# A change to a kernel

A Trainium2 kernel in raw Bass. Each change is traced through the code before it is run; then its result is given, and at the end why.

## The inputs

From the reference program:

~~~python
D_MODEL = 1024
BATCH = 1
SEQ = 512
DEPTH = 1
CHUNK = 64
EPS = 1e-6
A_HEADS = 8
A_KV_HEADS = 2
A_HEAD_DIM = 64
A_GROUP = A_HEADS // A_KV_HEADS
A_WINDOW = 128
A_WINDOW_CHUNKS = A_WINDOW // CHUNK
REL_BUCKETS = 32
REL_MAX_DIST = 128
B_HEADS = 4
B_KEY_DIM = 128
B_VAL_DIM = 128
B_CONV = 4
B_CONV_CH = 2 * B_HEADS * B_KEY_DIM + B_HEADS * B_VAL_DIM
MEM_LEN = 256
X_HEADS = 4
X_HEAD_DIM = 128
N_GROUPS = 4
EXPERTS_PER_GROUP = 8
N_EXPERTS = N_GROUPS * EXPERTS_PER_GROUP
TOP_K_IN_GROUP = 2
D_EXPERT = 256
IN_SIZES = (A_HEADS * A_HEAD_DIM, A_KV_HEADS * A_HEAD_DIM, A_KV_HEADS * A_HEAD_DIM,
            B_HEADS * B_KEY_DIM, B_HEADS * B_KEY_DIM, B_HEADS * B_VAL_DIM, B_HEADS * B_VAL_DIM,
            B_HEADS, B_HEADS, D_MODEL, D_MODEL)
IN_COLS = sum(IN_SIZES)
kernel_name = "hybrid_swa_gdn_hmoe_block"
~~~

The reference program's inputs, by name, type and shape:

~~~text
x: float32 [1, 512, 1024]
mem: float32 [1, 256, 1024]
rel_bias_table: float32 [32, 8]
norm_mix_g: float32 [1, 1024]
w_in: float32 [1, 1024, 4872]
a_sink: float32 [1, 8]
b_conv_w: float32 [1, 4, 1536]
b_A_log: float32 [1, 4]
b_dt_bias: float32 [1, 4]
b_norm_g: float32 [1, 128]
w_up_a: float32 [1, 512, 1024]
w_up_b: float32 [1, 512, 1024]
w_out: float32 [1, 1024, 1024]
norm_x_g: float32 [1, 1024]
norm_mem_g: float32 [1, 1024]
w_cq: float32 [1, 1024, 512]
w_ck: float32 [1, 1024, 512]
w_cv: float32 [1, 1024, 512]
w_co: float32 [1, 512, 1024]
norm_ffn_g: float32 [1, 1024]
w_group_router: float32 [1, 1024, 4]
b_group_router: float32 [1, 4]
w_expert_router: float32 [1, 1024, 32]
b_expert_router: float32 [1, 32]
w_exp_gate: float32 [1, 32, 1024, 256]
w_exp_up: float32 [1, 32, 1024, 256]
w_exp_down: float32 [1, 32, 256, 1024]
norm_final_g: float32 [1024]
~~~

## The kernel

This version passes the check below. Parts that the changes do not touch are left out, as marked.

~~~python
from contextlib import ExitStack
import numpy as np
# ... lines 3 to 8 stand in the diff
AX = mybir.AxisListType.X
P = 128
T = 512
NT = T // P
D = 1024
KD = D // P
EPS = 1e-6
A_HEADS, A_DIM, WIN = 8, 64, 64
A_KEYS = 3 * WIN
BIAS_W = 192
B_HEADS = 4
X_HEADS = 4
MEM = 256
NM = MEM // P
BUCKETS = 32
EXPERTS, GROUPS, PER_GROUP, FE = 32, 4, 8, 256
CAP = 64
ROUNDS = T // CAP
ROUND_SLOTS = CAP * EXPERTS
SLOTS = T * EXPERTS
PAD_TOKEN = 1 << 20
LEVELS = [1, 2, 4, 8, 16, 32, 64]
BANKS = 8
# ... lines 32 to 38 stand in the diff
BIG = 1e30
C_AQ, C_AK, C_BQ, C_BZ, C_AB, C_GA, C_GB = 0, 512, 768, 2304, 2816, 2824, 3848
K_ID, K_INCL, K_STRICT, K_ONES, K_M1T, K_LEVEL = 0, 1, 2, 3, 4, 5
# ... lines 42 to 73 left out
def job_order():
    jobs = [("vec",)] + [("hT", "mix", t, q) for t in range(NT) for q in range(2)]
    jobs += [("conv", 0)]
    for i in range(1, 12):
        if i == 4:
            jobs.append(("bias",))
        jobs.append(("conv", i))
# ... lines 81 to 87 stand in the diff
            out += [(kind, a), (kind, b)]
        for n in range(1, len(LEVELS)):
            out += [("P", a, n), ("P", b, n)]
# ... lines 91 to 107 left out
    for k, job in enumerate(delta):
        jobs.append(job)
        while n < len(other) and n * len(delta) < (k + 1) * len(other):
            jobs.append(other[n])
            n += 1
# ... lines 113 to 119 stand in the diff
    jobs += [("cq", h) for h in range(X_HEADS)]
    jobs += [job for stage, t in [("xs", 0), ("xs", 1), ("xp", 0), ("xs", 2), ("xv", 0), ("xp", 1), ("xs", 3), ("xv", 1),
                                  ("xp", 2), ("co", 0), ("xv", 2), ("xp", 3), ("co", 1), ("xv", 3), ("co", 2)]
             for job in ([(stage, t)] if stage == "xv" else [(stage, t, 0), (stage, t, 1)])]
    ffn = [[("hT", "ffn", t, q) for q in range(2)] for t in range(NT)]
    jobs += ffn[0] + [("rt", 0), ("co", 3, 0)] + ffn[1] + [("co", 3, 1), ("rt", 1)] + ffn[2] + [("rt", 2)]
# ... lines 126 to 132 stand in the diff
    k = job[0]
    if k == "conv":
        return [("w_in", C_BQ + 256 * (job[1] // 2))]
    if k == "z":
        return [("w_in", C_BZ + 256 * job[1])]
    if k == "aq":
        return [("w_in", C_AQ), ("w_in", C_AQ + 256)]
    if k in ("ak", "av"):
        return [("w_in", C_AK)]
    if k == "ga":
        return [("w_in", C_GA + 256 * (job[1] // 2))]
    if k == "gb":
        return [("w_in", C_GB + 256 * (job[1] // 2))]
    if k in ("ua", "ub"):
        return [(k, 512 * (job[1] // 4))]
    if k == "wo":
        return [("wo", 256 * job[1])]
    if k == "ck":
        return [("ck", 256 * job[1])]
    if k == "cv":
        return [("cv", 0), ("cv", 256)]
    if k == "cq":
        return [("cq", 256 * (job[1] // 2))]
    if k == "co":
        return [("co", 512 * job[2])]
    return []
def program(nc, x, mem, rel_bias_table, norm_mix_g, w_in, a_sink, b_conv_w, b_A_log, b_dt_bias, b_norm_g,
# ... lines 160 to 162 left out
    jobs = job_order()
    at = {job: n for n, job in enumerate(jobs)}
    nth = {}
    for who in ("act", "dve"):
        for n, job in enumerate(j for j in jobs if emptied_by(j) == who):
            nth[job] = n + 1
    softmax_at = {jobs[at[("pt", t, 0)] - SOFTMAX_LEAD]: t for t in range(NT)}
    norm_at = {jobs[at[("ty", c)] - NORM_LEAD]: c for c in (0, 2)}
    chunks, last_use = [], {}
    for job in jobs:
        for c in chunks_of(job):
            if c not in last_use:
# ... lines 175 to 180 stand in the diff
    y_rows = nc.dram_tensor("y_rows", (ROUND_SLOTS, D), F32, kind="Internal").ap()
    y_more = nc.dram_tensor("y_more", (SLOTS - ROUND_SLOTS, D), F32, kind="Internal").ap()
    with ExitStack() as ctx:
        def sb(name, shape, dt=F32):
            return ctx.enter_context(nc.sbuf_tensor(name, shape, dt))
        def sem(name):
            return ctx.enter_context(nc.semaphore(name))
        bank = ctx.enter_context(nc.psum_tensor("bank", [P, BANKS, 512], F32))
        xres = sb("xres", [P, NT, D])
        hT = sb("hT", [P, KD, T])
        mT = hT
        rows = sb("rows", [P, 2, D])
        ring = sb("ring", [P, RING, CHUNK_W])
        cst = sb("cst", [P, K_ALL])
        ids = sb("ids", [P, NT], I32)
# ... lines 196 to 202 stand in the diff
                a = buf[:, top[0]:top[0] + words]
                top[0] += words
                assert top[0] <= limit, top[0]
                return a.rearrange(pattern, **kw) if pattern else a
            return cut
        cut = cutter(arena, arena_words)
# ... lines 209 to 211 left out
        zs = cut(NT * T, "p (i h d) -> p i h d", i=NT, h=B_HEADS)
        aqT = cut(4 * T, "p (i t) -> p i t", i=4)
        yaT = aqT
# ... lines 215 to 221 stand in the diff
        work = {}
        for name in ("e", "x", "a", "at", "xt", "bgk", "kd", "bv", "aqk", "w"):
            work[name] = cut(2 * T, "p (b h l) -> p b h l", b=2, h=B_HEADS)
        work["p"] = work["e"]
        u_sb = cut(T, "p (h l) -> p h l", h=B_HEADS)
# ... lines 227 to 243 stand in the diff
        gated = rt[:, 0:P]
        hid = gated
        gate_th = gated
        hidT = rt[:, P:2 * P]
        ysb = rows[:, :, :].rearrange("p t (b n) -> p (t b) n", n=512)[:, 0:DEEP]
        cut = cutter(tiny, 768)
# ... lines 250 to 256 left out
        squares, var, rstd, newton = cut(20), cut(32), cut(32), cut(32)
# ... lines 258 to 262 left out
        cut = cutter(rt, 1280)
# ... lines 264 to 270 left out
        before = cut(160, "p (t e) -> p t e", t=NT + 1)
# ... lines 272 to 288 left out
        first_in = sem("first_in")
        small_in = sem("small_in")
# ... lines 291 to 296 stand in the diff
        rstd_ready = sem("rstd_ready")
        rows_ready = sem("rows_ready")
# ... lines 299 to 320 left out
        merged_ready = sem("merged_ready")
# ... lines 322 to 325 left out
        pad_out, listed, idx_in = sem("pad_out"), sem("listed"), sem("idx_in")
        xg_clear = sem("xg_clear")
        w_loaded = [sem(f"w_loaded{b}") for b in range(UNROLL)]
        idx_set, gathering, turning, loading = sem("idx_set"), sem("gathering"), sem("turning"), sem("loading")
        gathered = [sem(f"gathered{b}") for b in range(UNROLL)]
# ... lines 331 to 342 left out
        def steps(eng, own):
# ... lines 344 to 350 left out
            def after(ins, s=own):
                ins.then_inc(s, 1)
                eng.wait_ge(s, count(s))
            def tell(s):
                eng.sem_inc(s, 1)
                count(s)
            return after, mark, tell, counted
        def job_done(eng, job):
            eng.wait_ge(done, at[job] + 1)
        def job_empty(eng, job):
# ... lines 361 to 366 stand in the diff
            _, n, tp = job
            return zs[:, 2 * tp:2 * tp + 2, 2 * n:2 * n + 2, :].rearrange("p t h d -> p t (h d)")
        def scores_of(t):
            n = A_KEYS if t else P
# ... lines 371 to 374 left out
        HALF = P // 2
# ... lines 376 to 379 left out
        first = [
# ... lines 381 to 403 left out
        def chunk_source(c, lo):
            kind, c0 = c
# ... lines 406 to 410 left out
        def expert_parts(b):
            w = arena[:, b * EW:(b + 1) * EW] if b < UNROLL - 1 else ring[:, :, :].rearrange("p r w -> p (r w)")
            return [w[:, 0:KD * FE].rearrange("p (k f) -> p k f", k=KD),
                    w[:, KD * FE:2 * KD * FE].rearrange("p (k f) -> p k f", k=KD),
                    w[:, 2 * KD * FE:EW].rearrange("p (k n) -> p k n", k=2)]
        def expert_sources(e):
            pick = bass.ds(e, 1) if not isinstance(e, int) else slice(e, e + 1)
            return [w_exp_gate[0, pick].rearrange("o (p k) f -> (o p) k f", k=KD),
                    w_exp_up[0, pick].rearrange("o (p k) f -> (o p) k f", k=KD),
                    w_exp_down[0, pick].rearrange("o (k p) n -> (o p) k n", p=P)]
        @block.sync
# ... lines 422 to 431 stand in the diff
                if n == RING - 1:
# ... lines 433 to 476 stand in the diff
                parts, sources = expert_parts(b), expert_sources(i * UNROLL + b)
                sp.wait_ge(w_loaded[(b - 2) % UNROLL], i * 48 + (48 if b >= 2 else 0))
                sp.sem_inc(loading, 1)
                sp.wait_ge(gu_done, i * UNROLL + (b + 1 - UNROLL))
                for n in range(2):
                    sp.dma_start(parts[n], sources[n]).then_inc(w_loaded[b], 16)
                sp.wait_ge(down_done, i * UNROLL + (b + 1 - UNROLL))
                sp.dma_start(parts[2], sources[2]).then_inc(w_loaded[b], 16)
# ... lines 485 to 490 left out
            with sp.If(most > CAP):
                sp.wait_ge(down_done, EXPERTS)
                for r, e, n in rounds(sp):
                    sp.wait_ge(more_down, n + 1)
                    sp.dma_start(idx_all[0:CAP, :], slot_token.rearrange("(s e) o -> s (e o)", e=EXPERTS)[bass.ds(r * CAP, CAP), :]).then_inc(more_idx_in, 16)
                    for part, src in zip(expert_parts(UNROLL - 1), expert_sources(e)):
                        sp.dma_start(part, src).then_inc(more_w, 16)
            for t in range(NT):
                sp.wait_ge(fin_ready, t + 1)
                sp.dma_start(out[0, t * P:(t + 1) * P, :], xres[:, t, :]).then_inc(out_done, 16)
            sp.wait_ge(out_done, 16 * NT)
# ... lines 502 to 512 stand in the diff
                    for ch in (norm_at[job], norm_at[job] + 1):
                        o_c = o_sb[:, ch % 2]
# ... lines 515 to 546 left out
            pool.wait_ge(pad_out, 16)
# ... lines 548 to 557 left out
            def gather(i, count):
                for b in range(count):
                    if not isinstance(i, int) or i * UNROLL + b >= DEEP:
                        pool.wait_ge(turned, i * UNROLL + (b + 1 - DEEP))
                    col = idx_all[0:CAP, i * UNROLL + b:i * UNROLL + b + 1] if isinstance(i, int) else idx_all[0:CAP, bass.ds(i * UNROLL + b, 1)]
                    pool.tensor_copy(idx[b][0:CAP, :], col).then_inc(idx_set, 1)
                    pool.wait_ge(idx_set, i * UNROLL + b + 1)
# ... lines 565 to 572 left out
            def pick(table, slots, bound, sems):
                for t in range(NT):
                    for j in range(2):
                        pool.indirect_dma_start(out=arena[:, (2 * t + j) * D:(2 * t + j + 1) * D], out_offset=None, in_=table,
                                                in_offset=bass.IndirectOffsetOnAxis(ap=slots[j][:, t:t + 1], axis=0),
                                                bounds_check=bound, oob_is_err=False).then_inc(sems[2 * t + j], 16)
# ... lines 579 to 596 left out
        def _(pe):
            def chunk_here(c):
                pe.wait_ge(chunk_in[place[c] % RING], 32 * (place[c] // RING + 1))
            def sums(o, pairs):
# ... lines 601 to 613 stand in the diff
                    return pe.transpose(o[:, 0:n], vec_rows[0:n, :], ident[0:n, 0:n])
                if k == "bias":
                    return sums(o[0:A_HEADS, 0:BIAS_W], [(table[0:BUCKETS, :], cst[0:BUCKETS, K_BUCKET:K_BUCKET + BIAS_W])])
                if k == "hT":
                    _, phase, t, q = job
                    if phase == "ffn":
                        pe.wait_ge(hrow_ready, t + 1)
                    else:
                        pe.wait_ge(rows_ready, NORM_TILES[phase] + t + 1)
# ... lines 623 to 636 stand in the diff
                        pe.wait_ge(small_in, SMALL)
                    pe.wait_ge(sq_ready, i + 1)
                    for t in range(NT):
                        ins = sums(o[:, t:t + 1], [(conv_sq[:, i % 2, t * P:(t + 1) * P], const(K_ONES)[:, 0:1])])
                    return ins
                if k == "ab":
                    for t in range(NT):
                        ins = sums(o[:, 8 * t:8 * t + 8], [(hT[:, kk, t * P:(t + 1) * P], w_ab[:, kk, :]) for kk in range(KD)])
                    return ins
# ... lines 646 to 652 stand in the diff
                    sums(o[:, 0:16], [(const(K_INCL), g_tok)])
                    return sums(o[:, 16:32], [(const(K_ONES), g_tok)])
                if k == "aq":
                    j = job[1]
                    for kk in range(KD):
                        for v, c in enumerate(chunks_of(job)):
                            ins = pe.matmul(o[HALF * v:HALF * v + HALF, :], wide(c)[:, kk, 64 * j:64 * j + 64], hT[:, kk, :],
                                            start=(kk == 0), stop=(kk == KD - 1))
# ... lines 661 to 667 stand in the diff
                    if t == 0 and g == 0:
                        for need in (("aq", 3), ("ak",)):
                            job_empty(pe, need)
                    v, n = g // 2, A_KEYS if t else P
                    first = t * P - WIN if t else 0
# ... lines 673 to 688 left out
                if k == "pv":
# ... lines 690 to 692 left out
                    for v in range(2):
                        pairs = [(av[:, t, HALF * v:HALF * v + HALF], pt_own[:, 4 * v:4 * v + 4, :])]
# ... lines 695 to 698 left out
                if k in ("G", "kk", "qk", "tA", "tk", "tAT", "tv", "w", "u", "o1", "o2", "S", "ty", "P", "XP", "PX"):
# ... lines 700 to 708 left out
                    for s, v in waits.get(k, []):
# ... lines 710 to 724 left out
                    for h in range(B_HEADS):
                        pairs = {
# ... lines 727 to 738 left out
                        turn = {"tA": lambda: w["x"][:, h], "tAT": lambda: w["a"][:, h], "tk": lambda: qkv[:, 4 + h, tok],
                                "tv": lambda: qkv[:, 8 + h, tok], "ty": lambda: zs[:, c, h]}
                        if k in turn:
                            ins = pe.transpose(oh4[:, h], turn[k](), ident)
                        else:
# ... lines 744 to 761 stand in the diff
                    for i in range(2):
                        ins = sums(o[:, MEM * i:MEM * i + MEM], [(wide(chunks_of(job)[0])[:, kk, P * i:P * i + P], memT[:, kk, :]) for kk in range(KD)])
                    return ins
                if k == "cv":
                    m = job[1]
                    for i, c in enumerate(chunks_of(job)):
                        ins = sums(o[:, 256 * i:256 * i + 256], [(memT[:, kk, m * P:(m + 1) * P], wide(c)[:, kk, :]) for kk in range(KD)])
# ... lines 769 to 776 stand in the diff
                    for i in range(2):
                        h = 2 * hp + i
                        ins = sums(o[:, MEM * i:MEM * i + MEM], [(cqT[:, h, t * P:(t + 1) * P], ckT[:, h, :])])
                    return ins
                if k == "xp":
                    _, t, hp = job
# ... lines 783 to 787 left out
                if k == "xv":
                    t = job[1]
                    job_empty(pe, ("xp", t, 1))
                    for h in range(X_HEADS):
                        ins = sums(oh4[:, h], [(cv[:, m, h * P:(h + 1) * P], probT[t % 2][:, h, m, :]) for m in range(NM)])
                    return ins
# ... lines 794 to 800 stand in the diff
                    return sums(o[:, 0:36], [(hT[:, kk, t * P:(t + 1) * P], w_rt[:, kk, :]) for kk in range(KD)])
                if k == "pos":
# ... lines 803 to 815 left out
            def turn(b, s):
                pe.sem_inc(turning, 1)
                for kk in range(KD):
                    src = xg[:, b % DEEP, :].rearrange("p (d k) -> p k d", k=KD)[:, kk, :]
# ... lines 820 to 840 left out
            def expert(i, b, turn_next):
                e1 = i * UNROLL + b + 1
                pe.wait_ge(w_loaded[b], 48 * i + 48)
# ... lines 844 to 873 left out
        def _(act):
            after, _, _, _ = steps(act, step["act"])
            def copy(o, i, s, scale=1.0):
# ... lines 877 to 899 stand in the diff
                e = emptied["act"]
                if k == "o2":
# ... lines 902 to 907 left out
                if k == "bias":
                    act.wait_ge(biasf_ready, 1)
                    act.dma_start(bias_rows, bias_f[0:A_HEADS, :].rearrange("p (o c) -> p o c", o=1).to_broadcast([A_HEADS, WIN, BIAS_W])).then_inc(bias_out, 16)
                    act.wait_ge(bias_out, 16)
                    act.wait_ge(bias_clear, 1)
                    for lo in (0, WIN):
                        src = bass.AP(tensor=bias_rows.tensor, offset=bias_rows.offset + WIN - 1,
                                      ap=[[BIAS_W - 1, WIN], [WIN * BIAS_W, A_HEADS], [1, 2 * WIN]])
                        act.dma_start(bias[lo:lo + WIN, :, lo:lo + 2 * WIN], src).then_inc(bias_in, 16)
# ... lines 917 to 970 left out
                if k == "tAT":
                    copy(work["at"][:, c % 2], oh4, e)
                if k == "w":
                    copy(work["w"][:, c % 2], oh4, e, scale=-1.0)
                if k == "u":
# ... lines 976 to 981 stand in the diff
                    norm_rows("mem", NM, lambda t: rows[:, t, :])
                if k == "ck":
                    copy(ckT[:, 2 * c:2 * c + 2, :], o.rearrange("p (h m) -> p h m", h=2), e)
                if k == "cv":
                    copy(cv[:, c, :], o, e)
                if k == "wo" and job[1:] == (3, 1):
                    act.wait_ge(res_ready, 1)
                    job_done(act, ("hT", "mem", NM - 1, 1))
                    norm_rows("x", NT, lambda t: xres[:, t, :])
                if k == "cq":
                    copy(cqT[:, c, :], o, e)
                if k == "xs":
                    _, t, hp = job
# ... lines 995 to 1002 stand in the diff
                                                   scale=float(P) ** -0.5, accum_out=stat[:, 8 + h:9 + h])
                        after(ins, e if i else step["act"])
                if k == "xp":
                    if job[1] >= 2 and c == 0:
# ... lines 1007 to 1019 stand in the diff
                if k == "rt" and c == NT - 1:
                    act.wait_ge(grp_ready, 1)
# ... lines 1022 to 1027 left out
            def act_experts(i, count):
                for b in range(count):
# ... lines 1030 to 1033 left out
                    act.wait_ge(y_out[y], i * (32 * UNROLL // DEEP) + 32 * (b // DEEP) + 32)
                    nc.scalar.activation(ysb[:, y, :], bank[:, 4 + b % 2, :], ACT.Copy).then_inc(y_sb, 1)
                    act.wait_ge(y_sb, e1 + 2)
                    for half in range(2):
                        dst = y_rows.rearrange("(s e) n -> s e n", e=EXPERTS)[0:CAP, bass.ds(i * UNROLL + b, 1), 512 * half:512 * half + 512]
                        act.dma_start(dst.rearrange("s o n -> s (o n)"), ysb[CAP * half:CAP * half + CAP, y, :]).then_inc(y_out[y], 16)
# ... lines 1040 to 1045 left out
            with act.If(most > CAP):
# ... lines 1047 to 1050 left out
                for r, e, n in rounds(act):
# ... lines 1052 to 1057 left out
                    for half in range(2):
                        dst = y_more.rearrange("(s e) n -> s e n", e=EXPERTS)[bass.ds(r * CAP - CAP, CAP), bass.ds(e, 1), 512 * half:512 * half + 512]
                        act.dma_start(dst.rearrange("s o n -> s (o n)"), ysb[CAP * half:CAP * half + CAP, 0, :]).then_inc(more_out, 16)
# ... lines 1061 to 1066 left out
        def _(dve):
# ... lines 1068 to 1078 left out
            def rms(base, n, s=None):
                dve.wait_ge(squared, base + n)
# ... lines 1081 to 1084 left out
            def tap(i, s):
                n = 3 * KD + 12 * (3 - s) + i
                return cols[:, n:n + 1]
# ... lines 1088 to 1093 stand in the diff
                mine = emptied_by(job) == "dve"
                if job in norm_at:
                    ch = norm_at[job]
                    job_empty(dve, ("o2", ch + 1))
# ... lines 1098 to 1112 left out
                if k == "bias":
                    after(nc.vector.tensor_copy(bias_f[0:A_HEADS, :], o[0:A_HEADS, 0:BIAS_W]), biasf_ready)
                    tell(e)
                if k == "hT" and mine:
# ... lines 1117 to 1122 stand in the diff
                    for s in range(1, 4):
                        ins = stt(out=y[:, s:T], in0=o[:, 0:T - s], scalar=tap(c, s), in1=y[:, s:T], op0=ALU.mult, op1=ALU.add)
                        if s < 3:
# ... lines 1126 to 1194 left out
                if k in ("kk", "qk"):
                    b, dst, dec = c % 2, *(("x", "a") if k == "kk" else ("aqk", "e"))
                    dve.wait_ge(dec_ready, 2 * c + (1 if k == "kk" else 2))
# ... lines 1198 to 1238 left out
                if k in ("ua", "ub"):
                    job_empty(dve, ("g" + k[1], c))
                    g = (gate_a if k == "ua" else gate_b)[:, c, :]
                    if k == "ua" and c == 0:
                        job_done(dve, ("gb", 7))
                    if k == "ua":
                        after(stt(out=mT[:, c, :], in0=g, scalar=1.0, in1=o, op0=ALU.add, op1=ALU.mult), e)
                    else:
# ... lines 1247 to 1252 stand in the diff
                    after(stt(out=xs, in0=o.rearrange("p (t c) -> p t c", t=2), scalar=0.5, in1=xs, op0=ALU.mult, op1=ALU.add), e)
                    if (q, tp) == (3, 1):
# ... lines 1255 to 1260 stand in the diff
                    _, t, hp = job
                    job_done(dve, job)
                    nm = stat[:, 4 + 2 * hp:6 + 2 * hp]
# ... lines 1264 to 1270 left out
                if k == "co":
                    _, t, n = job
                    xs = xres[:, t, 512 * n:512 * n + 512]
# ... lines 1274 to 1281 left out
                            job_done(dve, ("hT", "ffn", tile - 2, 1))
# ... lines 1283 to 1331 left out
            def dve_experts(i, count):
                for b in range(count):
                    e1 = i * UNROLL + b + 1
                    dve.wait_ge(turned, e1)
                    nc.vector.tensor_copy(xgT[:, b % 2, :, :], bank[:, 0, :].rearrange("p (k s) -> p k s", k=KD)).then_inc(turned_sb, 1)
# ... lines 1337 to 1347 left out
            with dve.If(most > CAP):
                for r, e, n in rounds(dve):
                    dve.wait_ge(more_turned, n + 1)
                    nc.vector.tensor_copy(xgT[:, 0, :, :], bank[:, 0, :].rearrange("p (k s) -> p k s", k=KD)).then_inc(more_turned_sb, 1)
# ... lines 1352 to 1391 left out
~~~

## The check

Each version is built for the chip and then run in the instruction-level simulator with its race detector on. The run must end, and the outputs must be finite and agree with the reference within bounds. A version can fail by a data race, a semaphore race, a deadlock, NaN or inf, wrong values, a read of memory that it has not written, or a refusal by the build. The simulator fills memory that was never written with NaN and refuses most reads of bytes that still belong to an earlier tile.

## Change 1, to the kernel above

~~~diff
--- before.py
+++ after.py
@@ -3,6 +3,7 @@
 import concourse.bass as bass
 from concourse import mybir
 F32 = mybir.dt.float32
+F32R = mybir.dt.float32r
 I32 = mybir.dt.int32
 ALU = mybir.AluOpType
 ACT = mybir.ActivationFunctionType
@@ -32,7 +33,6 @@
 RING = 3
 CHUNK_W = 2048
 UNROLL = 6
-EARLY = 4
 EW = 2 * KD * FE + 2 * D
 TURNS, REST = divmod(EXPERTS, UNROLL)
 DEEP = 3
@@ -81,7 +81,7 @@
         if i >= 3 and i - 3 < 8:
             jobs.append(("ss", i - 3))
     jobs += [("ab",), ("z", 0, 0), ("gcum",), ("z", 0, 1), ("z", 1, 0), ("z", 1, 1)]
-    jobs += [("aq", j) for j in range(4)] + [("ak",), ("av",)]
+    jobs += [("ak",), ("av",)] + [("aq", j) for j in range(4)]
     def chunk_pair(a, b):
         out = []
         for kind in ("G", "kk", "qk", "tA", "tk", "tAT", "tv"):
@@ -113,7 +113,7 @@
     jobs += [("gb", f) for f in range(3)] + [("ty", 2), ("ty", 3)] + [("gb", f) for f in range(3, 8)]
     jobs += [("hT", "mem", t, q) for t in range(NM) for q in range(2)]
     jobs += [("ck", 0), ("ck", 1)]
-    jobs += [(k, f) for f in range(8) for k in ("ua", "ub")]
+    jobs += [(k, f) for k in ("ua", "ub") for f in range(8)]
     jobs += [("wo", q, tp) for q in range(4) for tp in range(2)]
     jobs += [("cv", 0), ("cv", 1)]
     jobs += [("hT", "x", t, q) for t in range(NT) for q in range(2)]
@@ -126,7 +126,8 @@
     jobs += ffn[3] + [("rt", 3), ("pos",)]
     return jobs
 SOFTMAX_LEAD, NORM_LEAD = 3, 3
-ON_ACT = {"o2", "tAT", "w", "u", "ty", "ga", "gb", "pt", "pv", "aq", "ak", "av", "ck", "cv", "cq", "xs", "xp", "xv"}
+ON_ACT = {"o2", "tAT", "w", "u", "ty", "ga", "gb", "pt", "pv", "aq", "ak", "av", "ck", "cv", "cq", "xs", "xp"}
+SPLIT = {"conv", "z", "ak", "av", "ua", "ub", "wo", "cq", "co"}
 def emptied_by(job):
     return "act" if job[0] in ON_ACT or job[:2] == ("hT", "ffn") else "dve"
 def chunks_of(job):
@@ -175,6 +176,16 @@
                 chunks.append(c)
             last_use[c] = job
     place = {c: n for n, c in enumerate(chunks)}
+    first_use = {}
+    for job in jobs:
+        for c in chunks_of(job):
+            first_use.setdefault(c, job)
+    split_chunks = [c for c in chunks if first_use[c][0] in SPLIT]
+    part_of = {c: m for m, c in enumerate(split_chunks)}
+    split_at = {}
+    said = {("ua", 0): ("gb", 5), ("ua", 512): ("gb", 7), ("co", 512): ("xs", 0, 0)}
+    for m, c in enumerate(split_chunks[1:], 1):
+        split_at[said.get(c) or first_use[split_chunks[m - 1]]] = m
     bias_rows = nc.dram_tensor("bias_rows", (A_HEADS, WIN, BIAS_W), F32, kind="Internal").ap()
     h_rows = nc.dram_tensor("h_rows", (T, D), F32, kind="Internal").ap()
     slot_token = nc.dram_tensor("slot_token", (SLOTS, 1), I32, kind="Internal").ap()
@@ -196,7 +207,11 @@
         tiny = sb("tiny", [P, 768])
         rt = sb("rt", [P, 1280])
         arena_words = 32768
-        arena = sb("arena", [P, arena_words])
+        with nc.sbuf_tensor("arena", [P, arena_words], F32) as arena:
+            pass
+        sb("arena_below", [P, arena_words // 2])
+        h_hi, h_lo = sb("h_hi", [P, KD, T], F32R), sb("h_lo", [P, KD, T], F32R)
+        w_part = sb("w_part", [P, 2, 2, CHUNK_W], F32R)
         def cutter(buf, limit, start=0):
             top = [start]
             def cut(words, pattern=None, **kw):
@@ -215,7 +230,7 @@
         ybT = qkv[:, 8:12, :]
         akT = cut(T)
         av = cut(NT * P, "p (i t) -> p i t", i=NT)
-        bias = cut(A_HEADS * A_KEYS, "p (h k) -> p h k", h=A_HEADS)
+        bias = rows[:, :, :].rearrange("p t d -> p (t d)")[:, 0:A_HEADS * A_KEYS].rearrange("p (h k) -> p h k", h=A_HEADS)
         score = cut(A_HEADS * A_KEYS)
         pt_own = cut(A_HEADS * P, "p (h k) -> p h k", h=A_HEADS)
         pt_prev = cut(A_HEADS * P, "p (h k) -> p h k", h=A_HEADS)
@@ -227,17 +242,16 @@
         state = cut(T, "p (h l) -> p h l", h=B_HEADS)
         o_sb = cut(2 * T, "p (b h l) -> p b h l", b=2, h=B_HEADS)
         conv_y, conv_th, conv_sq = gate_a[:, 0:2, :], gate_a[:, 2:4, :], gate_a[:, 4:6, :]
-        cut = cutter(arena, arena_words, EARLY * EW)
-        ckT = cut(X_HEADS * MEM, "p (h m) -> p h m", h=X_HEADS)
-        cv = cut(NM * X_HEADS * P, "p (m c) -> p m c", m=NM)
-        cqT = cut(X_HEADS * T, "p (h t) -> p h t", h=X_HEADS)
-        oxT = cqT
-        prob, probT = cut(X_HEADS * MEM), cut(X_HEADS * MEM)
-        ring_p = ring[:, place[("cq", 256)] % RING, :]
-        prob = [v.rearrange("p (h m) -> p h m", h=X_HEADS) for v in (prob, ring_p[:, 0:X_HEADS * MEM])]
-        probT = [v.rearrange("p (h m t) -> p h m t", h=X_HEADS, m=NM) for v in (probT, ring_p[:, X_HEADS * MEM:])]
-        memT = cut(KD * MEM, "p (k m) -> p k m", k=KD)
-        gain_ffn, gain_out = arena[:, arena_words - 2 * D:arena_words - D], arena[:, arena_words - D:arena_words]
+        memT = arena[:, 10240:12288].rearrange("p (k m) -> p k m", k=KD)
+        cqT = arena[:, 12288:14336].rearrange("p (h t) -> p h t", h=X_HEADS)
+        ckT = arena[:, 14336:15360].rearrange("p (h m) -> p h m", h=X_HEADS)
+        cv = arena[:, 15360:16384].rearrange("p (m c) -> p m c", m=NM)
+        hT_flat = hT[:, :, :].rearrange("p k t -> p (k t)")
+        prob = [hT_flat[:, D * n:D * n + D].rearrange("p (h m) -> p h m", h=X_HEADS) for n in range(2)]
+        probT = [hT_flat[:, D * n:D * n + D].rearrange("p (h m t) -> p h m t", h=X_HEADS, m=NM) for n in (2, 3)]
+        gain_slot = place[("cq", 256)] % RING
+        gain_ffn, junk = ring[:, gain_slot, 0:D], ring[:, gain_slot, D:2 * D]
+        gain_out = arena[:, arena_words - D:arena_words]
         cut = cutter(hT[:, :, :].rearrange("p k t -> p (k t)"), KD * T)
         xg = cut(DEEP * D, "p (b d) -> p b d", b=DEEP)[0:CAP]
         xgT = cut(2 * KD * CAP, "p (b k s) -> p b k s", b=2, k=KD)
@@ -291,6 +305,10 @@
         mem_in = sem("mem_in")
         gains_in = sem("gains_in")
         chunk_in = [sem(f"chunk_in{i}") for i in range(RING)]
+        w_hi, w_lo = sem("w_hi"), sem("w_lo")
+        h_hi_ready = {k: sem("h_hi_" + k) for k in ("mix", "x", "y", "m", "ox")}
+        h_lo_ready = {k: sem("h_lo_" + k) for k in ("mix", "x", "y", "m")}
+        m_lo_pool = sem("m_lo_pool")
         done = sem("done")
         emptied = {"act": sem("emptied_act"), "dve": sem("emptied_dve")}
         squared = sem("squared")
@@ -361,6 +379,14 @@
             eng.wait_ge(emptied[emptied_by(job)], nth[job])
         def chunk(c):
             return ring[:, place[c] % RING, :]
+        def chunk_free(eng, c):
+            if c in part_of:
+                eng.wait_ge(w_lo, part_of[c] + 1)
+            else:
+                job_done(eng, last_use[c])
+        def parts_free(eng, m):
+            if m >= 2:
+                job_done(eng, last_use[split_chunks[m - 2]])
         def bank_of(job):
             return bank[:, at[job] % BANKS, :]
         def zs_of(job):
@@ -422,10 +448,11 @@
         def _(sp):
             for t in range(NT):
                 sp.dma_start(xres[:, t, :], x[0, t * P:(t + 1) * P, :]).then_inc(x_in[t], 16)
-            pieces = [(b, i) for b in range(EARLY) for i in range(3)]
+            def load_part(b, i):
+                sp.dma_start(expert_parts(b)[i], expert_sources(b)[i]).then_inc(w_loaded[b], 16)
             for n, c in enumerate(chunks):
                 if n >= RING:
-                    job_done(sp, last_use[chunks[n - RING]])
+                    chunk_free(sp, chunks[n - RING])
                 for lo in (0, HALF):
                     dst = chunk(c)[lo:lo + HALF, :].rearrange("p (k c) -> p k c", k=4 if c[0] in ("ua", "ub", "co") else 8)
                     sp.dma_start(dst, chunk_source(c, lo)).then_inc(chunk_in[n % RING], 16)
@@ -433,44 +460,34 @@
                     for dst, src in small:
                         sp.dma_start(dst, src).then_inc(small_in, 16)
                 if n == RING:
-                    job_done(sp, ("hT", "mix", NT - 1, 1))
+                    sp.dma_start(slot_token.rearrange("(p n) o -> p (n o)", p=P), pad_list).then_inc(pad_out, 16)
+                if n == place[("w_in", C_GB)] + 1:
+                    job_empty(sp, ("sc", NT - 1, 3))
                     sp.dma_start(rows[:, :, :], mem[0].rearrange("(t p) d -> p t d", p=P)).then_inc(mem_in, 16)
-                    sp.dma_start(slot_token.rearrange("(p n) o -> p (n o)", p=P), pad_list).then_inc(pad_out, 16)
-                if n >= place[("wo", 768)]:
-                    if pieces and pieces[0] == (0, 0):
-                        job_empty(sp, ("ub", 7))
-                        job_done(sp, ("ub", 7))
-                    for b, i in pieces[:3]:
-                        sp.dma_start(expert_parts(b)[i], expert_sources(b)[i]).then_inc(w_loaded[b], 16)
-                    del pieces[:3]
-            assert not pieces
-            job_done(sp, ("cv", 1))
-            job_empty(sp, ("cv", 1))
+                if n == place[("wo", 768)]:
+                    sp.wait_ge(merged_ready, KD)
+                    for i in range(3):
+                        load_part(0, i)
+                if n == place[("co", 0)]:
+                    job_done(sp, ("cv", 1))
+                    for i in range(3):
+                        load_part(1, i)
+            chunk_free(sp, ("cq", 256))
             sp.dma_start(gain_ffn, norm_ffn_g[0:1, :].to_broadcast([P, D])).then_inc(gains_in, 16)
-            last_in = {slot: max((last_use[c] for c in chunks if place[c] % RING == slot), key=at.get) for slot in range(RING)}
-            last_in[place[("cq", 256)] % RING] = ("xv", NT - 1)
-            def load_part(b, i):
-                sp.dma_start(expert_parts(b)[i], expert_sources(b)[i]).then_inc(w_loaded[b], 16)
-            def write_row(t):
+            chunk_free(sp, chunks[-1])
+            for slot in range(RING):
+                if slot != gain_slot:
+                    load_part(UNROLL - 1, slot)
+            for t in range(NT):
                 sp.wait_ge(hrow_ready, t + 1)
                 sp.dma_start(h_rows[t * P:(t + 1) * P, :], rows[:, t % 2, :]).then_inc(hrow_out[t % 2], 16)
-            write_row(0)
-            job_done(sp, ("xv", NT - 1))
-            load_part(EARLY, 0)
-            load_part(EARLY, 2)
-            for slot in range(RING):
-                if last_in[slot][0] != "co":
-                    load_part(EARLY + 1, slot)
-            write_row(1)
-            write_row(2)
+            job_done(sp, ("co", NT - 1, 1))
+            for b in range(2, UNROLL - 1):
+                for i in range(3):
+                    load_part(b, i)
             sp.wait_ge(squared, 10 + NT)
+            load_part(UNROLL - 1, gain_slot)
             sp.dma_start(gain_out, norm_final_g.rearrange("(o d) -> o d", o=1).to_broadcast([P, D])).then_inc(gains_in, 16)
-            write_row(3)
-            job_done(sp, ("co", NT - 1, 1))
-            load_part(EARLY, 1)
-            for slot in range(RING):
-                if last_in[slot][0] == "co":
-                    load_part(EARLY + 1, slot)
             sp.wait_ge(listed, 16 * 2 * NT)
             sp.dma_start(idx_all[0:CAP, :], slot_token.rearrange("(s e) o -> s (e o)", e=EXPERTS)[0:CAP, :]).then_inc(idx_in, 16)
             def load_expert(i, b):
@@ -502,11 +519,24 @@
         @block.gpsimd
         def _(pool):
             after, _, _, _ = steps(pool, step["pool"])
+            def low_part(m):
+                c = split_chunks[m]
+                parts_free(pool, m)
+                pool.wait_ge(chunk_in[place[c] % RING], 32 * (place[c] // RING + 1))
+                pool.wait_ge(w_hi, m + 1)
+                after(pool.tensor_tensor(w_part[:, m % 2, 1, :], chunk(c), w_part[:, m % 2, 0, :].bitcast(F32), ALU.subtract), w_lo)
+            low_part(0)
+            job_done(pool, ("hT", "mix", NT - 1, 1))
             after(pool.memset(bias[:, :, :], -BIG), bias_clear)
             pool.wait_ge(small_in, SMALL)
             after(pool.tensor_scalar(gain_b, gain_b, 0.5, None, ALU.mult))
             for job in jobs:
                 k, c = job[0], job[-1]
+                if job in split_at:
+                    low_part(split_at[job])
+                if k == "ub" and c < 4:
+                    pool.wait_ge(h_hi_ready["m"], c + 1)
+                    after(pool.tensor_tensor(h_lo[:, c, :], mT[:, c, :], h_hi[:, c, :].bitcast(F32), ALU.subtract), m_lo_pool)
                 if job in norm_at:
                     pool.wait_ge(o_ready, norm_at[job] // 2 + 1)
                     pool.wait_ge(zs_ready, 4)
@@ -601,13 +631,29 @@
                 for n, (l, r) in enumerate(pairs):
                     ins = pe.matmul(o, l, r, start=(n == 0), stop=(n == len(pairs) - 1))
                 return ins
+            def split_sums(o, pairs):
+                for n, ((l_hi, l_lo), (r_hi, r_lo)) in enumerate(pairs):
+                    pe.matmul(o, l_hi, r_hi, start=(n == 0), stop=False)
+                    pe.matmul(o, l_hi, r_lo, start=False, stop=False)
+                    ins = pe.matmul(o, l_lo, r_hi, start=False, stop=(n == len(pairs) - 1))
+                return ins
+            def w_parts(c, kk, lo, n, k=KD):
+                start = kk * (CHUNK_W // k) + lo
+                return [w_part[:, part_of[c] % 2, i, start:start + n] for i in range(2)]
+            def h_parts(kk, columns=slice(0, T)):
+                return h_hi[:, kk, columns], h_lo[:, kk, columns]
             def wide(c, k=KD):
                 return chunk(c).rearrange("p (k c) -> p k c", k=k)
             def emit(job):
                 k, o = job[0], bank_of(job)
                 oh4 = o.rearrange("p (h l) -> p h l", h=4)
                 for c in chunks_of(job):
-                    chunk_here(c)
+                    if k in SPLIT:
+                        pe.wait_ge(w_hi, part_of[c] + 1)
+                        pe.wait_ge(w_lo, part_of[c] + 1)
+                    else:
+                        chunk_here(c)
+                c0 = chunks_of(job)[0] if chunks_of(job) else None
                 if k == "vec":
                     pe.wait_ge(first_in, FIRST)
                     n = 3 * KD + 48
@@ -623,14 +669,15 @@
                     for j in range(4):
                         ins = pe.transpose(oh4[:, j], rows[:, t % 2, (4 * q + j) * P:(4 * q + j + 1) * P], ident)
                     return ins
-                if k in ("conv", "ga", "gb", "ak"):
-                    if k == "conv":
-                        c, off = chunks_of(job)[0], P * (job[1] % 2)
-                        if job[1] == 0:
-                            job_empty(pe, ("hT", "mix", NT - 1, 1))
-                    else:
-                        c, off = chunks_of(job)[0], 0 if k == "ak" else P * (job[1] % 2)
-                    return sums(o, [(wide(c)[:, kk, off:off + P], hT[:, kk, :]) for kk in range(KD)])
+                if k in ("conv", "ak"):
+                    if job == ("conv", 0):
+                        pe.wait_ge(h_hi_ready["mix"], 2 * NT)
+                        pe.wait_ge(h_lo_ready["mix"], 2 * NT)
+                    off = P * (job[1] % 2) if k == "conv" else 0
+                    return split_sums(o, [(w_parts(c0, kk, off, P), h_parts(kk)) for kk in range(KD)])
+                if k in ("ga", "gb"):
+                    off = P * (job[1] % 2)
+                    return sums(o, [(wide(c0)[:, kk, off:off + P], hT[:, kk, :]) for kk in range(KD)])
                 if k == "ss":
                     i = job[1]
                     if i == 0:
@@ -646,7 +693,7 @@
                 if k == "z":
                     for i in range(2):
                         t = 2 * job[2] + i
-                        ins = sums(o[:, 256 * i:256 * i + 256], [(hT[:, kk, t * P:(t + 1) * P], wide(chunks_of(job)[0])[:, kk, :]) for kk in range(KD)])
+                        ins = split_sums(o[:, 256 * i:256 * i + 256], [(h_parts(kk, slice(t * P, (t + 1) * P)), w_parts(c0, kk, 0, 256)) for kk in range(KD)])
                     return ins
                 if k == "gcum":
                     pe.wait_ge(g_ready, 1)
@@ -661,7 +708,7 @@
                     return ins
                 if k == "av":
                     for t in range(NT):
-                        ins = sums(oh4[:, t], [(hT[:, kk, t * P:(t + 1) * P], wide(("w_in", C_AK))[:, kk, P:2 * P]) for kk in range(KD)])
+                        ins = split_sums(oh4[:, t], [(h_parts(kk, slice(t * P, (t + 1) * P)), w_parts(c0, kk, P, P)) for kk in range(KD)])
                     return ins
                 if k == "sc":
                     _, t, g = job
@@ -744,18 +791,21 @@
                             ins = sums(oh4[:, h], pairs[k]())
                     return ins
                 if k in ("ua", "ub"):
-                    f, src = job[1], yaT if k == "ua" else ybT
+                    f = job[1]
                     if f == 0:
-                        job_empty(pe, ("pv", NT - 1) if k == "ua" else ("ty", NT - 1))
-                    off = P * (f % 4)
-                    return sums(o, [(wide(chunks_of(job)[0], 4)[:, kk, off:off + P], src[:, kk, :]) for kk in range(4)])
+                        for sems in (h_hi_ready, h_lo_ready):
+                            pe.wait_ge(sems["y"], 1 if k == "ua" else 2)
+                    off, first = P * (f % 4), 0 if k == "ua" else 4
+                    return split_sums(o, [(w_parts(c0, kk, off, P, 4), h_parts(first + kk)) for kk in range(4)])
                 if k == "wo":
                     _, q, tp = job
                     if q == 0 and tp == 0:
-                        pe.wait_ge(merged_ready, KD)
+                        pe.wait_ge(h_hi_ready["m"], KD)
+                        pe.wait_ge(m_lo_pool, 4)
+                        pe.wait_ge(h_lo_ready["m"], 4)
                     for i in range(2):
                         t = 2 * tp + i
-                        ins = sums(o[:, 256 * i:256 * i + 256], [(mT[:, kk, t * P:(t + 1) * P], wide(chunks_of(job)[0])[:, kk, :]) for kk in range(KD)])
+                        ins = split_sums(o[:, 256 * i:256 * i + 256], [(h_parts(kk, slice(t * P, (t + 1) * P)), w_parts(c0, kk, 0, 256)) for kk in range(KD)])
                     return ins
                 if k == "ck":
                     job_empty(pe, ("hT", "mem", NM - 1, 1))
@@ -769,8 +819,9 @@
                     return ins
                 if k == "cq":
                     h = job[1]
-                    job_empty(pe, ("hT", "x", NT - 1, 1))
-                    return sums(o, [(wide(chunks_of(job)[0])[:, kk, P * (h % 2):P * (h % 2) + P], hT[:, kk, :]) for kk in range(KD)])
+                    pe.wait_ge(h_hi_ready["x"], 2 * NT)
+                    pe.wait_ge(h_lo_ready["x"], 2 * NT)
+                    return split_sums(o, [(w_parts(c0, kk, P * (h % 2), P), h_parts(kk)) for kk in range(KD)])
                 if k == "xs":
                     _, t, hp = job
                     job_empty(pe, ("cq", X_HEADS - 1))
@@ -794,7 +845,8 @@
                 if k == "co":
                     _, t, n = job
                     job_empty(pe, ("xv", t))
-                    return sums(o, [(oxT[:, kk, t * P:(t + 1) * P], wide(chunks_of(job)[0], 4)[:, kk, :]) for kk in range(4)])
+                    pe.wait_ge(h_hi_ready["ox"], t + 1)
+                    return split_sums(o, [(h_parts(kk, slice(t * P, (t + 1) * P)), w_parts(c0, kk, 0, 512, 4)) for kk in range(4)])
                 if k == "rt":
                     t = job[1]
                     job_empty(pe, ("hT", "ffn", t, 1))
@@ -877,23 +929,40 @@
                 after(nc.scalar.activation(o, i, ACT.Copy, scale=scale), s)
             for dst, src in first:
                 act.dma_start(dst, src).then_inc(first_in, 16)
+            def high_part(m):
+                c = split_chunks[m]
+                parts_free(act, m)
+                act.wait_ge(chunk_in[place[c] % RING], 32 * (place[c] // RING + 1))
+                copy(w_part[:, m % 2, 0, :], chunk(c), w_hi)
+            def high_of_hT(phase, t):
+                for q in range(2):
+                    job_empty(act, ("hT", phase, t, q))
+                    copy(h_hi[:, 4 * q:4 * q + 4, t * P:(t + 1) * P], hT[:, 4 * q:4 * q + 4, t * P:(t + 1) * P], h_hi_ready[phase])
             def norm_rows(phase, tiles, source):
                 base = NORM_TILES[phase]
                 for t in range(tiles):
-                    junk = rows[:, t % 2, :] if phase != "mem" else score[:, 0:D]
+                    dst = rows[:, t % 2, :] if phase != "mem" else score[:, 0:D]
                     if phase == "mix":
                         act.wait_ge(x_in[t], 16)
-                    after(nc.scalar.activation(junk, source(t), ACT.Square, accum_out=squares[:, base + t:base + t + 1]), squared)
+                    after(nc.scalar.activation(dst, source(t), ACT.Square, accum_out=squares[:, base + t:base + t + 1]), squared)
+                if phase == "mix":
+                    high_part(0)
                 act.wait_ge(rstd_ready, {"mix": 1, "mem": 2, "x": 3}[phase])
                 for t in range(tiles):
                     if t >= 2:
                         job_done(act, ("hT", phase, t - 2, 1))
                     after(nc.scalar.activation(rows[:, t % 2, :], source(t), ACT.Copy, scale=rstd[:, base + t:base + t + 1]), rows_ready)
+                    if phase != "mem" and t:
+                        high_of_hT(phase, t - 1)
+                if phase != "mem":
+                    high_of_hT(phase, tiles - 1)
             norm_rows("mix", NT, lambda t: xres[:, t, :])
             for n, job in enumerate(jobs):
                 k, o = job[0], bank_of(job)
                 oh4 = o.rearrange("p (h l) -> p h l", h=4)
                 c = job[-1]
+                if job in split_at:
+                    high_part(split_at[job])
                 mine = emptied_by(job) == "act"
                 if mine:
                     job_done(act, job)
@@ -976,6 +1045,16 @@
                     copy(u_sb[:, :, :], oh4, e)
                 if k == "ty":
                     copy(ybT[:, :, c * P:(c + 1) * P], oh4, e)
+                if job == ("gb", 5):
+                    job_done(act, job)
+                    for n, (y, need) in enumerate(((yaT, ("pv", NT - 1)), (ybT, ("ty", NT - 1)))):
+                        job_empty(act, need)
+                        copy(h_hi[:, 4 * n:4 * n + 4, :], y, h_hi_ready["y"])
+                if k == "ub":
+                    for kk in [c] if c < 4 else range(4, KD) if c == KD - 1 else []:
+                        job_done(act, job)
+                        act.wait_ge(merged_ready, kk + 1)
+                        copy(h_hi[:, kk, :], mT[:, kk, :], h_hi_ready["m"])
                 if job == ("gb", 0):
                     act.wait_ge(mem_in, 16)
                     job_done(act, ("pt", NT - 1, 3))
@@ -995,8 +1074,8 @@
                     act.wait_ge(xmax_ready, 3 * t + hp + 1)
                     if t >= 2 and hp == 0:
                         job_done(act, ("xp", t - 2, 1))
-                    if t == 1 and hp == 0:
-                        job_done(act, ("cq", X_HEADS - 1))
+                    if t == 0 and hp == 0:
+                        act.wait_ge(h_lo_ready["x"], 2 * NT)
                     for i in range(2):
                         h = 2 * hp + i
                         ins = nc.scalar.activation(prob[t % 2][:, h, :], o[:, MEM * i:MEM * i + MEM], ACT.Exp, bias=stat[:, 4 + h:5 + h],
@@ -1007,13 +1086,14 @@
                         job_done(act, ("xv", job[1] - 2))
                     copy(probT[job[1] % 2][:, 2 * c:2 * c + 2, :, :].rearrange("p h m t -> p (h m) t"), oh4, e)
                 if k == "xv":
-                    copy(oxT[:, :, c * P:(c + 1) * P], oh4, e)
+                    job_done(act, job)
+                    copy(h_hi[:, 0:4, c * P:(c + 1) * P], oh4, h_hi_ready["ox"])
                 if k == "co" and c == 1:
                     t = job[1]
                     job_empty(act, job)
                     if t == 0:
-                        job_empty(act, ("cv", 1))
-                    after(nc.scalar.activation(gain_out, xres[:, t, :], ACT.Square, accum_out=squares[:, 10 + t:11 + t]), squared)
+                        act.wait_ge(w_lo, part_of[("cq", 256)] + 1)
+                    after(nc.scalar.activation(junk, xres[:, t, :], ACT.Square, accum_out=squares[:, 10 + t:11 + t]), squared)
                 if job[:2] == ("hT", "ffn"):
                     _, _, t, q = job
                     copy(hT[:, 4 * q:4 * q + 4, t * P:(t + 1) * P], oh4, e)
@@ -1088,6 +1168,10 @@
             def silu(i):
                 dve.wait_ge(th_ready, i + 1)
                 after(stt(out=qkv[:, i, :], in0=conv_th[:, i % 2, :], scalar=1.0, in1=conv_y[:, i % 2, :], op0=ALU.add, op1=ALU.mult), silu_ready)
+            def low_of_hT(phase, t, q):
+                dve.wait_ge(h_hi_ready[phase], 2 * t + q + 1)
+                s = (slice(0, P), slice(4 * q, 4 * q + 4), slice(t * P, (t + 1) * P))
+                after(tt(h_lo[s], hT[s], h_hi[s].bitcast(F32), ALU.subtract), h_lo_ready[phase])
             for job in jobs:
                 k, o, c = job[0], bank_of(job), job[-1]
                 oh4 = o.rearrange("p (h l) -> p h l", h=4)
@@ -1117,6 +1201,12 @@
                     _, phase, t, q = job
                     dst = (memT if phase == "mem" else hT)[:, 4 * q:4 * q + 4, t * P:(t + 1) * P]
                     after(tt(dst, oh4, gcol[phase][:, 4 * q:4 * q + 4].rearrange("p (h o) -> p h o", o=1).to_broadcast([P, 4, P]), ALU.mult), e)
+                    if phase != "mem":
+                        if t:
+                            low_of_hT(phase, t - 1, q)
+                        if t == NT - 1 and q == 1:
+                            low_of_hT(phase, t, 0)
+                            low_of_hT(phase, t, 1)
                 if k == "conv":
                     y = conv_y[:, c % 2, :]
                     after(ts(y, o, tap(c, 0), None, ALU.mult))
@@ -1247,6 +1337,9 @@
                         after(stt(out=g, in0=g, scalar=1.0, in1=o, op0=ALU.add, op1=ALU.mult), e)
                         dve.wait_ge(e, nth[("ua", c)])
                         after(tt(mT[:, c, :], mT[:, c, :], g, ALU.add), merged_ready)
+                        for kk in range(4, KD) if c == KD - 1 else []:
+                            dve.wait_ge(h_hi_ready["m"], kk + 1)
+                            after(tt(h_lo[:, kk, :], mT[:, kk, :], h_hi[:, kk, :].bitcast(F32), ALU.subtract), h_lo_ready["m"])
                 if k == "wo":
                     _, q, tp = job
                     xs = xres[:, 2 * tp:2 * tp + 2, 256 * q:256 * q + 256]
@@ -1255,6 +1348,14 @@
                         dve.wait_ge(e, nth[job])
                         tell(res_ready)
                         rms(NORM_TILES["x"], NT, rstd_ready)
+                if job == ("gb", 5):
+                    for n, y in enumerate((yaT, ybT)):
+                        dve.wait_ge(h_hi_ready["y"], n + 1)
+                        after(tt(h_lo[:, 4 * n:4 * n + 4, :], y, h_hi[:, 4 * n:4 * n + 4, :].bitcast(F32), ALU.subtract), h_lo_ready["y"])
+                if k == "xv":
+                    dve.wait_ge(h_hi_ready["ox"], c + 1)
+                    s = (slice(0, P), slice(0, 4), slice(c * P, (c + 1) * P))
+                    after(tt(h_lo[s], oh4, h_hi[s].bitcast(F32), ALU.subtract), e)
                 if k == "gb" and c == 1:
                     rms(NORM_TILES["mem"], NM, rstd_ready)
                 if k == "xs":
~~~

### Trace

1. The hunks, in order.
- `F32R` is added and `EARLY` removed.
- `job_order`: `ak`, `av` move before `aq`; all `ua` now precede all `ub`.
- `xv` leaves `ON_ACT`, and `SPLIT` is added.
- `split_chunks`, `part_of`, `split_at` are new.
- `arena` is released, then covered by `arena_below`, `h_hi`, `h_lo`, `w_part`.
- `bias` moves to `rows`; `memT`, `cqT`, `ckT`, `cv`, `prob`, `probT`, `gain_ffn`, `junk` move.
- Semaphores `w_hi`, `w_lo`, `h_hi_ready`, `h_lo_ready`, `m_lo_pool` are new.
- SP: `chunk_free`, pad, mem and expert loads are reordered.
- Pool: `low_part` and the `ub` subtractions.
- PE: `split_sums`.
- ACT: `high_part`, `high_of_hT`, `y`, `m` and `ox` copies.
- DVE: the low halves.

2. Space. `arena_words` is 32768, or 131072 bytes per partition. The replacements take 65536 + 16384 + 16384 + 32768 = 131072, so growth is zero. With released bytes reused in order, `h_hi` is arena words 16384:20480, `h_lo` 20480:24576, `w_part` 24576:32768. The old cuts printed sum to 22528, leaving 10240 for the unseen lines 209 to 211. If those hold 10240, `zs` is 10240:12288, `yaT` 12288:14336, `akT`/`av` 14336:15360, `score` 15360:16896. The new fixed offsets match that exactly. The aliases are therefore deliberate and need timing checks.

3. Operand legality. ACT writes `w_part[:, m % 2, 0, :]`, Pool subtracts SBUF from SBUF into F32R, and DVE subtracts `oh4` (PSUM) with one SBUF input. The Trainium skill's PSUM page bars GpSimd from PSUM; no Pool operand is there. Both matmul operands of `split_sums` are F32R, and all accumulate in one bank with one `start`. The first product starts the group and the last stops it. This closes.

4. Split indices. Chunk places: conv 0-5, z 6-7, AK 8, AQ 9-10, ga 11-14, gb 15-18, ck 19-20, ua 21-22, ub 23-24, wo 25-28, cv 29-30, cq 31-32, co 33-34. Parts are conv 0-5, z 6-7, AK 8, ua 9-10, ub 11-12, wo 13-16, cq 17-18, co 19-20. The keys of `split_at` are distinct. `parts_free`: m=2 at `conv 2` needs `conv 1`; m=8 at `z 1 0` needs `z 0 1`; m=11 at `ua 4` needs `ua 3`; m=20 at `xs 0 0` needs `cq 3`. Each precedes its key, so no self-wait arises.

5. Can ACT deadlock at `gb 5`? m=9 needs chunk 21, and SP first waits chunk 18, whose last use is `gb 7`. PE reaches `gb 7` two jobs later; with 8 banks it needs only banks emptied before `gb 5`. At `gb 7`, m=10 needs chunk 22 and so `ck 0` done. That lies five jobs later, after four `hT mem` jobs emptied by DVE. `rows_ready` for mem was given at `gb 0`, and DVE's `h_hi_ready["y"]` wait was met at `gb 5`. Five is below eight. Both waits end.

6. Later ring waits: chunk 25 needs `w_lo` 11; chunk 28 needs `w_lo` 14, given at `ub 4`; then `merged_ready` 8 needs no further chunk. Chunks 32 and 33 need `cv 1` done, and PE has chunks 29 and 30. Chunk 34 needs `w_lo` 18. All are earlier work. Behind a split chunk, a reused `chunk_in` is counted on only after both its ACT and Pool readers signalled through `w_hi` and `w_lo`.

7. Does `w_part` slot 1 at `gb 5` trample `o_sb`, `state` or `w`? Its words start at 28672, inside them. ACT waits `chunk_in` of chunk 21, issued after `gb 7` is done. `gb 5` stands eight jobs after the final delta job, so bank reuse has already required the delta banks emptied, and `ty 3` is done. The named late readers are ordered. Whether a `state` initialisation comes before the early splits lies in left-out lines.

8. `mix` splits: ACT writes rows for t, then the high part of t-1; DVE at (1,0) waits count 1, which needs only tile 0 emptied. At (2,0) it waits count 3. The tail gives 8 and 8, matching `2 * NT`. Phase `x` repeats this, with overwrites behind `wo` on PE.

9. `y` and `m`: `copy(h_hi[:, 4 * n:4 * n + 4, :], y, ...)` counts 2, and DVE follows. At `ub c`, c below 4, ACT waits `job_done(act, job)`, so all `ua` reads of planes 0-3 are over; planes 4-7 wait for `ub 7`. Pool makes four low planes, DVE four, on separate semaphores. PE waits 8, 4, 4. No mixed incrementers exist.

10. `bias` in `rows`: Pool waits `hT mix 3 1` done before the memset; the mem load waits `job_empty(sp, ("sc", NT - 1, 3))` after chunk 16, which needs only ga chunk 13. `sc` needs no chunk above 16. ACT's DMA still waits `bias_clear`.

11. The pad DMA. Formerly it followed `job_done(sp, ("hT", "mix", NT - 1, 1))` and the last use of chunk 0. Now it follows only `w_lo` 1, which carries chunk 0's arrival, ACT's squares and Pool's first subtraction. Is `pad_list` written on chip? If DVE or the `first` DMAs fill it, nothing now orders the read and a race follows. Its definition is left out. A Pool write or a `small` load would have been unordered before too, so those are unlikely. A constant held in DRAM needs no order. The risk stays open; no printed line shows a writer.

12. `xv`: ACT reads the bank after `job_done`, and DVE waits `h_hi_ready["ox"]` before reading it. The two reads of one bank never overlap, which the PSUM page requires. DVE alone then signals `e`. PE `co` waits both. `prob` in `hT` begins after `h_lo_ready["x"]` 8, and `cq` no longer reads `hT`.

13. Expert loads. `EW` is 6144. Expert 0 at 0:6144 waits `merged_ready` 8; expert 1 at 6144:12288 waits `cv 1`, the last reader of `memT`. Experts 2-4 at 12288:30720 wait the last `co`. Expert 5 is the ring: slots 0 and 1 after `w_lo` 21, slot 2 after four `hrow_ready` and `squared` 10 + NT, so `gain_ffn` and `junk` are spent. `gain_out` at 31744 is clear of expert 4. Each `w_loaded` gets 48.

14. Precision: high·high, high·low and low·high are kept; only low·low is dropped, which is tiny against the bounds likely here.

15. Weighing. Deadlock, ring reuse and aliasing close on the printed lines, apart from step 7's `state` initialisation. The riskiest new access is ACT's `w_part` write at `gb 5`, closed by `pool`/ACT waiting `chunk_in` behind `gb 7`. An unclosed item is the earlier pad read, a possible data race that depends on an unseen definition. The forecast leans to a pass.

Verdict before the run: it passes the check (chance of passing: 64 in 100).

### Result

The version deadlocked.

~~~text
DeadlockException: Deadlock detected!
simulate(): machine quiescent with 8 timeline(s) still parked — deadlock:
  Core 0: ACT waits for DVE, DVE waits for PE, PE waits for ACT.
  The program has branches, so an instruction said to be still to come may never run.
  Core 0: ACT is stuck at I-5244 (Activation, kernel.py:929): emptied_dve (Sem125) is 184 and must be >= 185. DVE I-6798 (TensorTensor, kernel.py:1203) would add 1, but DVE is stuck at it; 18 more instructions would add to it.
  Core 0: DVE is stuck at I-6798 (TensorTensor, kernel.py:1203): done (Sem123) is 247 and must be >= 248. PE I-3589 (Matmult, kernel.py:670) would add 1, but comes 4 instructions after I-3585, where PE is stuck; 46 more instructions would add to it.
  Core 0: PE is stuck at I-3585 (EventSemaphore, just before kernel.py:670): emptied_act (Sem124) is 61 and must be >= 62. ACT I-5250 (Activation, kernel.py:929) would add 1, but comes 4 instructions after I-5244, where ACT is stuck; 29 more instructions would add to it.
  Core 0: SP is stuck at I-182 (DMACopy, kernel.py:476): w_lo (Sem112) is 18 and must be >= 19. PL I-589 (TensorTensor, kernel.py:527) would add 1, but PL is stuck at it; 2 more instructions would add to it.
  Core 0: PL is stuck at I-589 (TensorTensor, kernel.py:527): w_hi (Sem111) is 18 and must be >= 19. ACT I-5257 (Activation, kernel.py:929) would add 1, but comes 8 instructions after I-5244, where ACT is stuck; 2 more instructions would add to it.
~~~

## Trying a fix

ACT lacks `emptied_dve` 185, DVE lacks `done` 248, and PE lacks `emptied_act` 62. `norm_rows("x", ...)` runs whole at `("wo", 3, 1)`, before ACT empties `cv 0` and `cv 1`. Counting `("wo", 3, 1)` as i, the `cv` jobs are i+1 and i+2, and `hT x 3 0` and `3 1` are i+9 and i+10. With `BANKS` 8 these last two reuse the `cv` banks. The new tail `high_of_hT(phase, tiles - 1)` waits for both to be emptied, so ACT, DVE and PE wait in a circle. SP and Pool wait only behind it. With the `cv` copies left on ACT and the job order kept, a repair must let ACT empty both `cv` banks before the last tile's high part. Moving that call behind the `cv 1` copy keeps the job order and all counts; tile 2 ends at i+8, on DVE's `wo` bank.

~~~diff
--- before.py
+++ after.py
@@ -955,5 +955,5 @@
                     if phase != "mem" and t:
                         high_of_hT(phase, t - 1)
-                if phase != "mem":
+                if phase == "mix":
                     high_of_hT(phase, tiles - 1)
             norm_rows("mix", NT, lambda t: xres[:, t, :])
@@ -1064,4 +1064,6 @@
                 if k == "cv":
                     copy(cv[:, c, :], o, e)
+                    if c == NM - 1:
+                        high_of_hT("x", NT - 1)
                 if k == "wo" and job[1:] == (3, 1):
                     act.wait_ge(res_ready, 1)
~~~

ACT leaves `norm_rows` after tile 2, empties both `cv` banks, and only then waits for tile 3. PE can therefore transpose tile 3, DVE empties it, and ACT raises `h_hi_ready["x"]` from 6 to 8. DVE's last low parts and PE's `cq` then proceed. Space and totals stay the same. The remaining risk lies in stages the deadlock hid: `xv`, the expert loads over the reused arena, and the unseen readers there. The printed waits appear to cover them, so passing is likelier than not. Chance of passing: 74 in 100.

The patched version passed the check.

The run confirms that moving tile 3's high part behind the `cv 1` copy ends the deadlock, and the outputs agree; the patched version was not run on a chip. It cures the fault: all the split copies and their counts stay, and the only order that changes is ACT's own, which now copies both `cv` banks before tile 3's high part. The try's "must" is too strict: the half of that high part with `q` 0 needs only the `cv 0` bank emptied, and the half with `q` 1 the `cv 1` bank. The call could also stand at ACT's `cq 0`, before its `job_done`; that was not run.

## Why change 1 failed

The deciding rule is the one that the message shows: ACT runs its stream in order, so a wait of ACT that can end only through a later instruction of ACT never ends. Before the change the latest transpose that `norm_rows("x", ...)` waited for was (`hT`, `x`, 1, 1), by `job_done`, five jobs after `cv 0`, which needs no `cv` bank. A chip would hang too: these are real semaphore waits.

The trace in hindsight. Step 8 went wrong: "Phase `x` repeats this". It counted `h_hi_ready` and `h_lo_ready` for `mix` and, apart from the overwrites behind `wo`, took the two phases as alike. Bank reuse, which step 5 did test at `gb 5`, was not tested here.

In `mix`, the only job before the transposes is `vec`, so the wrap at `hT mix 3 1` meets a bank that DVE empties. In `x`, the printed `jobs += [("cv", 0), ("cv", 1)]` stands directly before the eight transposes, `ON_ACT` lists `cv`, and the call sits under `if k == "wo" and job[1:] == (3, 1)`. Those three lines, with `BANKS = 8`, `bank_of` and the added `high_of_hT(phase, tiles - 1)`, were enough to find the fault. PE's wait before it reuses a bank stands in left-out lines, but step 5 already counted on it, and the message shows PE stuck there.

Step 15's "Deadlock, ring reuse and aliasing close" falls with it as far as the deadlock goes. The early pad read left open in step 11 is untouched by the patch, and the patched version passed the race detector, so it is not a fault that the check met. Step 6's ring counts hold.

To carry over. When an engine gains waits inside a helper that runs ahead of its own later jobs, list the jobs that must finish for each wait and check whether one needs something that the same engine gives only after the helper, directly or through another engine. For banks, check it modulo the bank count.
